# Transformer block: forget-gate attention, pooling, memory cross-attention and gated feed-forward network

A Trainium2 kernel in Tile, and a series of changes to it. Each change is traced through the code, then its result is given.

The kernel runs one transformer block over 2048 tokens: projections, forget-gate attention and pooling, attention to a memory, and a gated feed-forward network. Most matmul operands are split into a high and a low part, and `mm3` adds three products of them in PSUM. In the feed-forward part `gate_up` goes through 22 weight tiles per pass, keeps two sets of three PSUM banks in alternation, and finishes tile `t` in round `t + 1`; `down` is a generator whose first steps `gate_up` issues in its closing round. Semaphores and slots are placed automatically from tile accesses, while `in_order(EN.SP)` keeps the instructions of TensorE and of the SP queue in the order of the code. Intermediate results such as `actd`, `act_sum` and `wsum` pass through DRAM tiles.

## The inputs

The reference program's inputs, by name, type and shape:

~~~text
x: float32 [1, 2048, 1024]
mem: float32 [1, 256, 1024]
g_mix: float32 [1, 1024]
w_in: float32 [1, 1024, 2056]
b_forget: float32 [1, 8]
g_q_fox: float32 [1, 64]
g_k_fox: float32 [1, 64]
w_pool: float32 [1, 4, 128, 128]
pool_scale: float32 [1, 512]
w_out: float32 [1, 1024, 1024]
g_mem_q: float32 [1, 1024]
g_mem_kv: float32 [1, 1024]
w_mem_q: float32 [1, 1024, 512]
w_mem_kv: float32 [1, 1024, 1024]
g_q_mem: float32 [1, 128]
g_k_mem: float32 [1, 128]
w_mem_out: float32 [1, 512, 1024]
g_ffn: float32 [1, 1024]
w_gate_up: float32 [1, 1024, 5632]
w_down: float32 [1, 2816, 1024]
~~~

## The kernel

This version passes the check below. Parts that the changes do not touch are left out, as marked.

~~~python
from contextlib import ExitStack
import concourse.bass as bass
import concourse.tile as tile
from concourse import mybir
from concourse.masks import make_identity
from concourse._compat import with_exitstack
F32 = mybir.dt.float32
F32R = mybir.dt.float32r
AF = mybir.ActivationFunctionType
ALU = mybir.AluOpType
AX = mybir.AxisListType
PSUM = bass.MemoryType.PSUM
DRAM = bass.MemoryType.DRAM
P = 128
S = 2048
D = 1024
KD = D // P
NT = S // P
H = 8
DH = 64
FOXW = H * DH
POOLW = D - FOXW
NG = 4
MEM = 256
MH = 4
MW = MH * P
FF = 2816
NF = FF // P
EPS = 1e-6
BIG = 3.0e38
QKVF = 3 * FOXW + H
ZB = QKVF // 4
@with_exitstack
def block_kernel(ctx: ExitStack, tc: tile.TileContext, x, xT, memT, cols, rows, w_qkvf, w_p, w_pool, w_out,
                 w_mem_q, w_mem_kv, w_mem_out, w_gu, w_down, g_ffn_row, out):
    nc = tc.nc
    EN = mybir.EngineType
    in_order = lambda *more: tc.manual_schedule(engines={EN.PE, *more})
    act, dve, pool, pe, sp = nc.scalar, nc.vector, nc.gpsimd, nc.tensor, nc.sync
    def opened(stack, name, bufs=1, **kw):
        return stack.enter_context(tc.tile_pool(name=name, bufs=bufs, reuse_waits="tile", **kw))
    def f(ap):
        return ap.bitcast(F32)
    def sub_hi(lo, src, hi, eng=None):
        (eng or dve).tensor_tensor(out=lo, in0=src, in1=f(hi), op=ALU.subtract)
    def mm3(ps, st, mv, first, last, goes_on=False):
        (sh, sl), (mh, ml) = st, mv
        pe.matmul(ps, lhsT=sh, rhs=mh, start=first, stop=False, skip_group_check=goes_on)
        pe.matmul(ps, lhsT=sh, rhs=ml, start=False, stop=False, skip_group_check=goes_on)
        pe.matmul(ps, lhsT=sl, rhs=mh, start=False, stop=last, skip_group_check=goes_on)
# ... lines 51 to 59 left out
    colt = cst.tile([P, 32], F32, name="colt")
    sp.dma_start(colt[:], cols)
    rowt = cst.tile([P, 200], F32, name="rowt")
# ... lines 63 to 67 left out
    ident = cst.tile([P, P], F32, name="ident")
    make_identity(nc, ident[:])
    identr = cst.tile([P, P], F32R, name="identr")
    dve.tensor_copy(identr[:], ident[:])
    ones = cst.tile([P, P], F32, name="ones")
    pool.memset(ones[:], 1.0)
    gffn = cst.tile([P, KD], F32, name="gffn")
    sp.dma_start(gffn[:], g_ffn_row.rearrange("(k p) -> p k", p=P))
    mhalf = cst.tile([P, 16], F32, name="mhalf")
    pool.memset(mhalf[:], -0.5)
    gqs = cst.tile([P, 2, DH], F32, name="gqs")
    dve.tensor_scalar(out=gqs[:, 0, :], in0=gqf, scalar1=-(DH ** -0.5), scalar2=None, op0=ALU.mult)
    dve.tensor_copy(gqs[:, 1, :], gkf)
    gqm = cst.tile([P, 1], F32, name="gqm")
    dve.tensor_scalar(out=gqm[:], in0=gq_mem, scalar1=P ** -0.5, scalar2=None, op0=ALU.mult)
    rstd = cst.tile([P, NT], F32, name="rstd")
    fl = cst.tile([P, H, NT], F32, name="fl")
    qkT = [dr.tile([4, P, S], F32, name=f"qkT{n}") for n in range(2 * H // 4)]
    vd = dr.tile([H, P, NT, P], F32, name="vd")
    cd = dr.tile([P, P], F32, name="cd")
    ld = [dr.tile([4, P], F32, name=f"ld{n}") for n in range(4 * H)]
    mkvd = dr.tile([4, P, 1024], F32, name="mkvd")
    catT = [dr.tile([FOXW, 512], F32, name=f"catT{n}") for n in range(4)]
    h1d = [dr.tile([P, D], F32, name=f"h1d{n}") for n in range(NT)]
    h2d = [dr.tile([P, D], F32, name=f"h2d{n}") for n in range(NT)]
    xTk = xT.rearrange("(k p) t -> p k t", p=P)
    B = 256
    hps = ExitStack()
    hpa = opened(hps, "hpa")
    def slab(n, pl=None, dt=F32):
        n = ("qs", "kh", "kl", "cb")[n]
        return (pl or hpa).tile([P, S], dt, tag=n, name=n, bufs=1)
# ... lines 100 to 102 left out
    class Slots:
        def __init__(self, pl, shape, name, n):
            self.pl, self.shape, self.name = pl, shape, name
            self.free = list(range(n))
        def take(self, dt):
            n = self.free.pop(0)
            return n, self.pl.tile(self.shape, dt, tag=f"{self.name}{n}", name=f"{self.name}{n}", bufs=1)
# ... lines 110 to 120 left out
    def x_split(tiles, part=None, qs=range(4)):
        for q in qs:
            n, raw = tiles[q]
            hi = xp.tile([P, 2, B], F32R, tag="xhi", name="xhi", bufs=8)
            act.copy(hi[:], raw[:])
            if part is not None:
                sq = xp.tile([P, 2, B], F32, tag="xsq", name="xsq", bufs=2)[:] if q else part
# ... lines 128 to 135 left out
    def x_part(tiles, k):
        return tuple(t_[:, k % 2] for t_ in tiles[k // 2])
    def x_parts(tiles):
        return tuple(zip(*(x_part(tiles, k) for k in range(KD))))
    def split_gain(hi, lo, raw, gain):
        act.activation(hi, raw, AF.Copy, scale=gain)
        dve.scalar_tensor_tensor(out=lo, in0=raw, scalar=gain, in1=f(hi), op0=ALU.mult, op1=ALU.subtract)
    def split(hi, lo, raw, gain=None, eng=None):
        if gain is None:
            act.copy(hi, raw)
            sub_hi(lo, raw, hi, eng)
        else:
            split_gain(hi, lo, raw, gain)
# ... lines 149 to 152 left out
    HIS = 16
    with ExitStack() as c0:
# ... lines 155 to 157 left out
        def token_sums(part):
            ssp = tpp.tile([P, 2], F32, tag="ss", name="ss", bufs=1)
            for j in range(2):
                for c in range(2):
                    pe.matmul(ssp[:, j:j + 1], lhsT=part[:, c, j * P:(j + 1) * P], rhs=ones[:, 0:1], start=c == 0,
                              stop=c == 1)
            return ssp
        def token_rstd(ssp, outp):
            ms = xp.tile([P, 2], F32, tag="ms", name="ms", bufs=2)
            dve.tensor_copy(ms[:], ssp[:])
            rsqrt(outp, ms[:])
# ... lines 169 to 172 left out
        kv = [[kvp.tile([P, MW], F32, name=f"kv{m}{a}") for a in range(2)] for m in range(2)]
# ... lines 174 to 176 left out
        def w_in_hi(k, dt):
            return wa.tile([P, QKVF], dt, tag=f"wh{k}", name=f"wh{k}", bufs=1)
        def load_kv(k):
            wk[k] = w_in_hi(k, F32)[:, :2 * MW]
            sp.dma_start(wk[k], w_mem_kv[k * P:(k + 1) * P, :])
        def split_kv(k):
            t_ = slab(k % 3, dt=F32R)
            hi, lo = t_[:, :2 * MW], t_[:, 2 * MW:]
            split(hi, lo, wk[k], g_mem_kv[:, k:k + 1])
            return hi, lo
        def load_w_in(k):
            n, raw = wsl.take(F32) if k < KD - 1 else (None, slab(3))
            w_raw[k] = n, raw[:, :QKVF]
            sp.dma_start(w_raw[k][1], w_qkvf[k * P:(k + 1) * P, :])
        def split_w_in(k):
            n, raw = w_raw[k]
            whi[k] = w_in_hi(k, F32R)
            wlo[k] = wsl.take(F32R)[1]
            split(whi[k][:], wlo[k][:], raw, g_mix[:, k:k + 1])
            wsl.free.append(n)
# ... lines 197 to 201 left out
        mpart = xp.tile([P, 2, B], F32, tag="part", name="part", bufs=1)
        mr = cst.tile([P, 2], F32, name="mr")
        for k in range(KD):
# ... lines 205 to 224 left out
            if k == 5:
                part = xp.tile([P, 2, B], F32, tag="part", name="part", bufs=1)
# ... lines 227 to 232 left out
        mks, msk = ([zp.tile([P, MH, P], F32, tag="st", name="mks", bufs=4) for _ in range(2)] for _ in range(2))
# ... lines 234 to 239 left out
        def mem_key_norms():
            for m in range(2):
                act.activation(msk[m][:], mks[m][:], AF.Square)
                ms = zp.tile([P, MH], F32, tag="mkms", name="mkms", bufs=2)
                dve.tensor_reduce(out=ms[:], in_=msk[m][:], axis=AX.X, op=ALU.add)
                rk = zp.tile([P, MH], F32, tag="mkr", name="mkr", bufs=2)
# ... lines 246 to 248 left out
        def mem_keys():
            for m in range(2):
                tp = tpp.tile([P, MH, P], F32, tag="tp", name="tp", bufs=3)
# ... lines 252 to 257 left out
        with ExitStack() as c1:
            zpp = opened(xstack, "zpp", space=PSUM)
            def project(i, j, hs, ls, ns, k_outer=False):
                zps = {n: zpp.tile([P, ZB], F32, tag="z", name="zps", bufs=4) for n in ns}
# ... lines 262 to 266 left out
            def scaled(i, zps):
                z = slab(i % 2)
                for n in zps:
                    act.activation(z[:, n * ZB:(n + 1) * ZB], zps[n][:], AF.Copy, scale=rstd[:, i:i + 1])
                return z
# ... lines 272 to 277 left out
            def normed_heads(i, z):
# ... lines 279 to 288 left out
                ms = zp.tile([P, 2 * H], F32, tag="zms", name="zms", bufs=2)
                dve.tensor_reduce(out=ms[:], in_=qf, axis=AX.X, op=ALU.add)
                rq = zp.tile([P, 2 * H], F32, tag="zrq", name="zrq", bufs=2)
# ... lines 292 to 304 left out
            def to_heads(i, zr, qs):
                for q in qs:
                    st = zp.tile([P, 4, P], F32, tag="st", name="st", bufs=4)
                    tp = tpp.tile([P, 4, P], F32, tag="tp", name="tp", bufs=3)
# ... lines 309 to 314 left out
            def project_p(hs, ls, zs, ks):
                per = NG // len(zs)
                for k, g in ([(k, g) for k in ks for g in range(NG)] if per == 1 else
                             [(k, g) for g in range(NG) for k in ks]):
                    mm3(zs[g // per][:, g % per], (wph[k][:, g * P:(g + 1) * P], wpl[k][:, g * P:(g + 1) * P]),
                        (hs[k], ls[k]), k == 0, k == KD - 1)
            def load_w_p(pl, k):
                wph[k] = pl.tile([P, POOLW], F32R, name=f"wph{k}")
                wpl[k] = pl.tile([P, POOLW], F32R, name=f"wpl{k}")
                w_raw[k] = zp.tile([P, 4, P], F32, tag="st", name="wpr", bufs=4)[:].rearrange("p a c -> p (a c)")
                sp.dma_start(w_raw[k], w_p[k * P:(k + 1) * P, :])
            def split_w_p(k):
                split(wph[k][:], wpl[k][:], w_raw[k], g_mix[:, k:k + 1])
            NPRE = 6
            NB = S // B
            zr, st_ = None, None
            for b in range(NB):
                hs, ls = x_parts(xt)
                for j in range(2):
# ... lines 334 to 356 left out
                    if j == 0:
                        if b + 1 < NB:
                            part = xp.tile([P, 2, B], F32, tag="part", name="part", bufs=1)
# ... lines 360 to 365 left out
            zs = [zpp.tile([P, 2, B], F32, tag="z", name="zp", bufs=4) for _ in range(NG)]
# ... lines 367 to 380 left out
    def load_values(h):
        v = hp.tile([P, NT, P], F32R, tag="v", name="v", bufs=2)
        sp.dma_start(f(v[:]), vd[h])
        return v
# ... lines 385 to 393 left out
    with xstack:
        wq_ = opened(xstack, "wo_pool", side="right")
        pt = opened(xstack, "pt", side="right")
        def load_split(pl, src, name, eng=None):
            hi = pl.tile([P, 512], F32R, name=name + "h")
            lo = pl.tile([P, 512], F32R, name=name + "l")
            raw = zp.tile([P, 4, P], F32, tag="st", name="wr", bufs=4)
# ... lines 401 to 405 left out
        def stat_bcast(b):
            diag = xp.tile([P, 2, B], F32, tag="xsq", name="diag", bufs=2)[:, 0].rearrange("p (j t) -> p j t", j=2)
# ... lines 408 to 410 left out
            rbp = tpp.tile([P, B], F32, tag="ss", name="rb", bufs=1)
            pe.matmul(rbp[:], lhsT=ones[:], rhs=diag, start=True, stop=True)
            rb = xp.tile([P, 2, B], F32, tag="xsq", name="rbs", bufs=2)[:, 0]
            act.copy(rb, rbp[:])
            return rb
        def windows(b, zs, rb, prev):
            pT = pt.tile([P, NG, HIS + B], F32, tag="pT", name="pT", bufs=2)
# ... lines 418 to 426 left out
            mixed = pt.tile([P, NG, B], F32, tag="mixed", name="mixed")
            for st in range(NG):
                sh = 1 << st
                lead = 2 * sh - 1
                nx = pt.tile([P, NG, HIS + B], F32, tag=f"s{st % 2}", name=f"s{st}")
# ... lines 432 to 441 left out
            mxh = pt.tile([P, NG, B], F32R, tag="mxh", name="mxh")
            mxl = pt.tile([P, NG, B], F32R, tag="mxl", name="mxl")
# ... lines 444 to 446 left out
        def pooled(mxh, mxl):
            poh = pt.tile([P, NG, B], F32R, tag="poh", name="poh")
            pol = pt.tile([P, NG, B], F32R, tag="pol", name="pol")
            for i in range(2):
                op = zpp.tile([P, 2, B], F32, tag="z", name="op", bufs=4)
# ... lines 452 to 458 left out
        def out_pool(b, poh, pol):
            for j in range(2):
                i = 2 * b + j
                ts = slice(j * P, (j + 1) * P)
                xr = pt.tile([P, D], F32, tag="xr", name="xr", bufs=4)
                sp.dma_start(xr[:], x[i * P:(i + 1) * P, :])
                for a in range(2):
                    ps = tpp.tile([P, 512], F32, tag="tp", name="oo", bufs=3)
# ... lines 467 to 472 left out
        def cumulated():
            HN = H * NT
            cp = lambda n: pt.tile([P, HN], F32, name=n)
# ... lines 476 to 484 left out
            tots = pt.tile([P, H, NT], F32, name="tots")
            car = pt.tile([P, H, NT], F32, name="car")
            tot = tpp.tile([P, HN], F32, tag="ss", name="tot", bufs=1)
# ... lines 488 to 493 left out
            loc = tpp.tile([P, HN], F32, tag="ss", name="loc", bufs=1)
# ... lines 495 to 497 left out
            ctp = tpp.tile([P, P], F32, tag="ss", name="ctp", bufs=1)
# ... lines 499 to 502 left out
        with in_order():
            prev, mxs, pos, cum = None, {}, {}, cumulated()
            for n in range(NB + 2):
                if n < NB:
# ... lines 507 to 509 left out
                    else:
                        zs = [zpp.tile([P, 2, B], F32, tag="z", name="zp", bufs=4) for _ in range(2)]
# ... lines 512 to 538 left out
    LEAD, LAG = 22, 3
    EX, X2, INV = 7, 2, 2
    BACK, SCALE = 22, 12
    SHARE = 8
# ... lines 543 to 545 left out
    def load_cat(i):
        c = hp.tile([P, NT, P], F32R, tag="v", name="v", bufs=2)
        cats[i] = c[:, :NG], c[:, NG:2 * NG], f(c[:, 2 * NG:3 * NG])
        sp.dma_start(cats[i][2], catT[i // 4][:, i % 4 * P:(i % 4 + 1) * P].rearrange("(k p) t -> p k t", p=P))
    def split_cat(i):
        hi, lo, raw = cats[i]
        dve.tensor_copy(hi, raw)
        sub_hi(lo, raw, hi)
    with ExitStack() as c0:
# ... lines 555 to 560 left out
        def later(n, fn):
            due.append([n, fn])
        def tick():
            for e_ in due:
                e_[0] -= 1
            for e_ in [e_ for e_ in due if e_[0] <= 0]:
                due.remove(e_)
                e_[1]()
        def score_items(unit):
            h, b = unit["u"]
            qs, kh, kl, cb, v = unit["head"]
            unit["l"] = l = tpool.tile([P, 4, 2], F32, tag="l", name="l", bufs=4)
            pool.memset(l[:], 0.0)
            unit["rows"] = []
            for q in range(4):
                i = 4 * b + q
                n = (i + 1) * P
                s = spool.tile([P, 512 * (b + 1)], F32, tag=f"s{b}", name=f"s{b}", bufs=4)
                unit["rows"].append(s)
                cm = hp.tile([P, 512], F32, tag="cm", name="cm", bufs=3)
# ... lines 581 to 583 left out
                mx = tpool.tile([P, 5], F32, tag="mx", name="mx", bufs=8)
                for c in range(b + 1):
# ... lines 586 to 588 left out
                    ps = sps.tile([P, 512], F32, tag="s", name="sps", bufs=3)
                    for a, kk in enumerate((kh, kl)):
                        pe.matmul(ps[:, :wn], lhsT=qs[:, i * P:(i + 1) * P], rhs=kk[:, 512 * c:512 * c + wn],
                                  start=(a == 0), stop=(a == 1))
                    dve.tensor_tensor_reduce(out=s[:, cs], in0=ps[:, :w], in1=(cm[:, :w] if c == b else cb[:, cs]),
                                             scale=1.0, scalar=BIG, op0=ALU.add, op1=ALU.min, accum_out=mx[:, c:c + 1])
                    if c == b:
# ... lines 596 to 599 left out
                        def expo(s=s, l=l, q=q, ng=ng, n=n, g=0):
                            w2 = min(1024, n - 1024 * g)
                            sl = slice(1024 * g, 1024 * g + w2)
                            act.activation(s[:, sl], s[:, sl], AF.Exp, bias=ng, scale=-1.0, accum_out=l[:, q, g:g + 1])
# ... lines 604 to 608 left out
        def inverse(unit):
            h, b = unit["u"]
            l = unit["l"]
            li = tpool.tile([P, 4], F32, tag="li", name="li", bufs=8)
# ... lines 613 to 616 left out
        def inverse_back(unit):
            h, b = unit["u"]
            unit["lb"] = lbs = tpool.tile([DH, 512], F32, tag="lbs", name="lbs", bufs=3)
            sp.dma_start(lbs[:], ld[4 * h + b].rearrange("q t -> (q t)").partition_broadcast(DH))
        def finish(unit, acc):
            h, b = unit["u"]
            fo = tpool.tile([DH, 512], F32, tag="fo", name="fo", bufs=3)
            act.copy(fo[:], acc[DH:, :])
            dve.tensor_tensor(out=fo[:], in0=acc[:DH, :], in1=fo[:], op=ALU.add)
            later(SCALE, lambda: scale(unit, fo))
        def scale(unit, fo):
            h, b = unit["u"]
            pool.tensor_tensor(out=fo[:], in0=fo[:], in1=unit["lb"][:], op=ALU.mult)
            pool.dma_start(catT[b][h * DH:(h + 1) * DH, :], fo[:])
        nchunk = [0]
        def value_items(unit):
            h, b = unit["u"]
            v = unit["head"][4]
            nk = 4 * (b + 1)
            acc = aps.tile([P, 512], F32, tag="acc", name="acc", bufs=2)
            wait = []
            state = dict(n=0)
            def weighted(j, qa, ph, pl):
                for pm in (ph, pl):
                    state["n"] += 1
                    pe.matmul(acc[:, qa * P:], lhsT=v[:, j, :], rhs=pm[:, qa * P:], start=state["n"] == 1,
                              stop=state["n"] == 2 * nk)
            def step(flush=False):
                for e_ in list(wait):
                    e_[0] -= 1
                    if e_[0] < 0 or flush:
                        wait.remove(e_)
                        weighted(*e_[1])
            for j in range(nk):
                q0 = max(0, j - 4 * b)
                qa = min(q0, 2)
                tp = tps.tile([P, 512], F32, tag="tp", name="tp", bufs=3)
                for q in range(q0, 4):
                    pe.transpose(tp[:, q * P:(q + 1) * P], unit["rows"][q][:, j * P:(j + 1) * P], ident[:])
                ph = tpool.tile([P, 512], F32R, tag="ph", name="ph", bufs=5)
                pl = tpool.tile([P, 512], F32R, tag="pl", name="pl", bufs=5)
# ... lines 658 to 663 left out
                if nchunk[0] % SHARE == 0 and 0 < j < nk - 4:
                    lag += 2
                    pf = tpool.tile([P, 512], F32, tag="pf", name="pf", bufs=2)
# ... lines 667 to 675 left out
            def drain():
                step(True)
                finish(unit, acc)
# ... lines 679 to 681 left out
        def halves(pl):
            t_ = [slab(n, pl, F32R) for n in range(4)]
            return [(t_[n // 4][:, n % 4 * 512:(n % 4 + 1) * 512], t_[2 + n // 4][:, n % 4 * 512:(n % 4 + 1) * 512])
                        for n in range(8)]
        def load_w_of():
            parts = halves(hpa)
            for n, (hi, lo) in enumerate(parts):
                wof[n // 2, n % 2] = hi, lo
                def load(n=n, hi=hi, lo=lo):
                    g, a = n // 2, n % 2
                    raw = spool.tile([P, 512], F32, tag="s0", name="wofr", bufs=4)
                    sp.dma_start(raw[:], w_out[g * P:(g + 1) * P, a * 512:(a + 1) * 512])
                    later(14, lambda: split(hi, lo, raw[:], eng=pool))
                later(4 + 4 * n, load)
        def load_w_q():
            parts = halves(hpb)
            for c in range(4):
                raw = spool.tile([P, 1024], F32, tag="s1", name="wqr", bufs=4)
                sp.dma_start(raw[:].rearrange("p (k c) -> p k c", k=2),
                             w_mem_q[c * 2 * P:(c + 1) * 2 * P, :].rearrange("(k p) c -> p k c", p=P))
                for n in range(2 * c, 2 * c + 2):
                    wq[n] = hi, lo = parts[n]
                    job = lambda hi=hi, lo=lo, n=n, v=raw[:, n % 2 * 512:(n % 2 + 1) * 512]: \
                          split(hi, lo, v, g_mem_q[:, n:n + 1])
                    if n < 2:
                        later(8 + 2 * n, job)
                    else:
                        rest.append(job)
        def all_scores():
            for un in units:
                h, b = un["u"]
                if b == 1 and h + 1 < H:
                    heads[h + 1] = (*load_head(h + 1, (hpa, hpb)[(h + 1) % 2]), load_values(h + 1))
                elif h + 1 == H and b == 3:
                    load_w_of()
                un["head"] = heads[h]
                yield from score_items(un)
            load_cat(0)
            later(8, lambda: split_cat(0))
            load_w_q()
        def all_values():
            for un in units:
                yield from value_items(un)
        with in_order(EN.DVE, EN.Activation):
            sg, vg = all_scores(), all_values()
            lead, more = 0, True
            while True:
                if more and lead < LEAD:
                    n = next(sg, None)
                    more = n is not None
                    lead += more
                else:
                    n = next(vg, None)
                    if n is None:
                        break
# ... lines 737 to 752 left out
    FT = 512
    hTd = [dr.tile([KD, P, FT], F32, name=f"hTd{n}") for n in range(S // FT)]
    actd = [[dr.tile([P, FT], F32, name=f"act{t}b{n}") for n in range(S // FT)] for t in range(NF)]
    SLABS = ("x11", "x12", "s2", "s1")
    NK = NF // 2
    wsum = [{f"t{n}": dr.tile([P, FT], F32, name=f"wt{n}k{k}") for n in range(1, 5)} for k in range(NK)]
    act_sum = [[{f"s{n}": dr.tile([P, FT], F32, name=f"as{n}k{k}p{p_}") for n in range(1, 5)} for k in range(NK)]
               for p_ in range(2)]
    late_d = {op: [dr.tile([P, FT], F32, name=f"{op}d{j}") for j in range(4)] for op in ("s3", "s4")}
    ops = {}
    def slab_op(op):
        n = SLABS.index(op)
        hi, lo = (slab(2 * (n % 2) + c, (hpa, hpb)[n // 2], F32R) for c in range(2))
        ops[op] = [(hi[:, j * FT:(j + 1) * FT], lo[:, j * FT:(j + 1) * FT]) for j in range(4)]
    def token_ops(ps_, j, raw, sums, names, eng=dve):
        x = dict(zip(("x11", "x12", "x21", "x22"), raw))
        for n, nm in enumerate(("x11", "x12", "x21", "x22")):
            sp.dma_start(x[nm], hTd[2 * ps_ + n // 2][j + 4 * (n % 2)])
        tt = lambda o, p_, q_, op, e_=dve: e_.tensor_tensor(out=o, in0=p_, in1=q_, op=op)
        put = lambda nm, v: split(*ops[nm][j], v) if nm in names else None
        put("x11", x["x11"])
        put("x12", x["x12"])
        s1, s2 = sums
        tt(s1, x["x21"], x["x22"], ALU.add)
        tt(s2, s1, x["x11"], ALU.subtract)
        put("s2", s2)
        put("s1", s1)
        put("x22", x["x22"])
        tt(x["x21"], x["x11"], x["x21"], ALU.subtract, eng)
        tt(x["x12"], x["x12"], s2, ALU.subtract, eng)
        for nm, v in (("s3", x["x21"]), ("s4", x["x12"])):
            if nm in names:
                put(nm, v)
            else:
                pool.dma_start(late_d[nm][j][:], v)
    LATE = 4
    def turn_normed(i, q, hn, tp):
        for e_ in range(4):
            pe.transpose(tp[:, e_], hn[:, e_ * P:(e_ + 1) * P], ident[:])
        st = hp.tile([P, 4, P], F32, tag="cm", name="hst", bufs=3)
        dve.tensor_tensor(out=st[:], in0=tp[:], in1=gffn[:, q:q + 4].unsqueeze(2).to_broadcast([P, 4, P]), op=ALU.mult)
        pool.dma_start(hTd[i // 4][q:q + 4, :, i % 4 * P:(i % 4 + 1) * P].rearrange("k p t -> p k t"), st[:])
    def raw_in_v(j):
        v = hp.tile([P, 4, FT], F32, tag="v", name="xraw", bufs=2)
        return [v[:, n] for n in range(4)], [hp.tile([P, FT], F32, tag="cm", name="xsum", bufs=3)[:] for _ in range(2)]
    with ExitStack() as c0:
# ... lines 799 to 803 left out
        def h1t(i):
            h1 = tk.tile([P, D], F32, tag="h1", name="h1", bufs=6)
            sp.dma_start(h1[:], h1d[i][:])
            return h1
        h1s = {}
        def load_tile(i):
            h1s[i] = h1t(i)
            for c in (i, i + 1):
                if c < NT and c not in cats:
                    load_cat(c)
                    split_cat(c)
        def out_fox(i, a):
            h1, (hi, lo, _) = h1s[i], cats[i]
            ps = bigp.tile([P, 512], F32, tag="mm", name="mmps", bufs=2)
# ... lines 818 to 821 left out
        def transposed(src, n, hi, lo, gain=None):
            turn(lambda: bigp.tile([P, 4, P], F32, tag="tp", name="tp2", bufs=2), src, n, hi, lo, gain)
        def query(h1):
            junk = tk.tile([P, D], F32, tag="pm", name="junk", bufs=2)
            ms = tk.tile([P, 1], F32, tag="hms", name="hms", bufs=2)
            act.activation(junk[:], h1[:], AF.Square, scale=1.0 / 32.0, accum_out=ms[:])
            r = tk.tile([P, 1], F32, tag="hr", name="hr", bufs=3)
            rsqrt(r[:], ms[:])
            hTh = tq.tile([P, KD, P], F32R, tag="hTh", name="hTh", bufs=1)
            hTl = tq.tile([P, KD, P], F32R, tag="hTl", name="hTl", bufs=1)
# ... lines 832 to 834 left out
        def query_norm(r, hTh, hTl):
            ps = bigp.tile([P, 512], F32, tag="mm", name="mmps", bufs=2)
            for k in range(KD):
                mm3(ps[:], (hTh[:, k], hTl[:, k]), wq[k], k == 0, k == KD - 1)
            mq = hp.tile([P, MH, P], F32, tag="cm", name="mq", bufs=3)
            act.activation(mq[:].rearrange("p h d -> p (h d)"), ps[:], AF.Copy, scale=r[:])
            sq = hp.tile([P, MH, P], F32, tag="cm", name="mqsq", bufs=3)
            act.activation(sq[:], mq[:], AF.Square)
            ms4 = tk.tile([P, MH], F32, tag="ms4", name="ms4", bufs=2)
            dve.tensor_reduce(out=ms4[:], in_=sq[:], axis=AX.X, op=ALU.add)
            r4 = tk.tile([P, MH], F32, tag="r4", name="r4", bufs=2)
# ... lines 846 to 848 left out
        def query_t(mq):
            mqh = tq.tile([P, MH, P], F32R, tag="mqh", name="mqh", bufs=1)
            mql = tq.tile([P, MH, P], F32R, tag="mql", name="mql", bufs=1)
            transposed(mq[:], MH, lambda q: mqh[:], lambda q: mql[:], gqm[:])
            return mqh, mql
        def softmax(mqh, mql):
            sc = bigp.tile([P, MH, MEM], F32, tag="sc", name="scps", bufs=1)
            for h in range(MH):
                mm3(sc[:, h], (mqh[:, h], mql[:, h]), (mkh[:, h], mkl[:, h]), True, True)
            ng = tk.tile([P, MH], F32, tag="ng4", name="ng4", bufs=2)
            dve.tensor_reduce(out=ng[:], in_=sc[:], axis=AX.X, op=ALU.max, negate=True)
            pm = tk.tile([P, MH, MEM], F32, tag="pm", name="pm", bufs=2)
            l4 = tk.tile([P, MH], F32, tag="l4", name="l4", bufs=2)
# ... lines 862 to 866 left out
        def weights_tm(pm, pTh, pTl, j):
            ts = slice(j * P, (j + 1) * P)
            transposed(pm[:].rearrange("p h (m t) -> p (h m) t", m=2), 2 * MH,
                       lambda q: pTh[:].rearrange("p h m t -> p (h m) t")[:, q:q + 4, ts],
                       lambda q: pTl[:].rearrange("p h m t -> p (h m) t")[:, q:q + 4, ts])
        def mem_values(pTh, pTl):
            moh = tk.tile([P, MH, B], F32R, tag="moh", name="moh", bufs=1)
            mol = tk.tile([P, MH, B], F32R, tag="mol", name="mol", bufs=1)
            for h2 in range(2):
                mo = bigp.tile([P, 2, B], F32, tag="mo", name="mops", bufs=2)
# ... lines 877 to 884 left out
        def mem_out(i, h1, mo, a):
            ts = slice((i % 2) * P, (i % 2 + 1) * P)
            as_ = slice(a * 512, (a + 1) * 512)
            ps = bigp.tile([P, 512], F32, tag="mm", name="mmps", bufs=2)
# ... lines 889 to 892 left out
            if a == 1:
# ... lines 894 to 896 left out
                hn = tk.tile([P, D], F32, tag="pm", name="hn", bufs=2)
                ms = tk.tile([P, 1], F32, tag="fms", name="fms", bufs=2)
                act.activation(hn[:], h1[:], AF.Square, scale=1.0 / 32.0, accum_out=ms[:])
                r = tk.tile([P, 1], F32, tag="fr", name="fr", bufs=2)
# ... lines 901 to 904 left out
        def ffn_turn(i):
            hn = hns.pop(i)
            for q in range(0, KD, 4):
                turn_normed(i, q, hn[:, q * P:(q + 4) * P], bigp.tile([P, 4, P], F32, tag="tp", name="tp2", bufs=2))
        with in_order(EN.SP):
# ... lines 910 to 918 left out
            mkv = [mkp.tile([P, 1024], F32R, name=f"mkv{n}") for n in range(4)]
# ... lines 920 to 922 left out
            for n in range(NT + 1):
                if n < NT:
                    mqd[n] = query_norm(*qd.pop(n))
                if n - 5 in hns and n < NT:
                    ffn_turn(n - 5)
                ahead = n < 4
                i = n + 2 if ahead else n + 1
                if i < NT and i not in h1s:
                    load_tile(i)
                    if not ahead:
# ... lines 933 to 937 left out
                elif n < 4:
                    for h in range(2 * n - 4, 2 * n - 2):
                        for a in range(2):
                            wm[h, a] = hi, lo = [w4.tile([P, 512], F32R, name=f"wm{h}{a}{c}") for c in "hl"]
                            raw = hp.tile([P, 512], F32, tag="cm", name="wmr", bufs=3)
                            sp.dma_start(raw[:], w_mem_out[h * P:(h + 1) * P, a * 512:(a + 1) * 512])
                            split(hi[:], lo[:], raw[:])
                i = n - 3
                if i % 2 == 1 and 0 <= i < NT:
                    mod[i // 2] = mem_values(*pts.pop(i // 2))
                i = n - 1
# ... lines 949 to 951 left out
                if 0 <= i < NT:
                    if i % 2 == 0:
                        pts[i // 2] = [tk.tile([P, MH, 2, B], F32R, tag=t, name=t, bufs=1) for t in ("pTh", "pTl")]
# ... lines 955 to 982 left out
    with hps, ExitStack() as c0:
        fb = opened(c0, "ffb")
        fps = opened(c0, "fps", space=PSUM)
        word = lambda: fb.tile([P, FT], F32R, tag="w", name="fw", bufs=16)[:]
        temp = lambda n: fb.tile([P, FT], F32, tag="t", name=n, bufs=14)[:]
        bank = lambda n: fps.tile([P, FT], F32, tag=f"bk{n}", name=f"bk{n}", bufs=1)[:]
        OPS = ("x11", "x12", "s2", "s1", "s3", "s4", "x22")
        def late_ops():
            for op in OPS[4:]:
                ops[op] = [tuple(fb.tile([P, FT], F32R, tag=f"{op}{c}{j}", name=f"{op}{c}{j}", bufs=1)[:]
                                 for c in "hl") for j in range(4)]
        def load_late(op):
            late_raw[op] = [temp("xr") for _ in range(4)]
            for j in range(4):
                sp.dma_start(late_raw[op][j], hTd[1][j + 4] if op == "x22" else late_d[op][j][:])
        def put_late(op):
            for j in range(4):
                split(*ops[op][j], late_raw[op][j])
        late_raw = {}
        def late_tile(i):
            halves = [temp("h2") for _ in range(2)]
            ms = fb.tile([P, 2], F32, tag="fms", name="fms", bufs=2)
            for a, hv in enumerate(halves):
                sp.dma_start(hv, h2d[i][:, a * FT:(a + 1) * FT])
                act.activation(bank(6 + a), hv, AF.Square, scale=1.0 / 32.0, accum_out=ms[:, a:a + 1])
            pool.tensor_tensor(out=ms[:, 0:1], in0=ms[:, 0:1], in1=ms[:, 1:2], op=ALU.add)
            r = fb.tile([P, 1], F32, tag="fr", name="fr", bufs=2)
            rsqrt(r[:], ms[:, 0:1])
            for hv in halves:
                act.activation(hv, hv, AF.Copy, scale=r[:])
            def turns_():
                for a, hv in enumerate(halves):
                    turn_normed(i, 4 * a, hv, bank(6 + a).rearrange("p (k t) -> p k t", k=4))
            return turns_
        def raw_in_t(j):
            raw = fb.tile([P, 4, FT], F32, tag="wd", name="xraw", bufs=1)
            return [raw[:, n] for n in range(4)], [hp.tile([P, FT], F32, tag="cm", name="xsum", bufs=3)[:]
                                                    for _ in range(2)]
        def weight_ops(t):
            raw = hp.tile([P, KD, 2, P], F32, tag="v", name="graw", bufs=2)
            sp.dma_start(raw[:], w_gu[t].rearrange("p (k a c) -> p k a c", k=KD, a=2))
            b = {(kh, a): raw[:, 4 * kh:4 * kh + 4, a] for kh in range(2) for a in range(2)}
            quad = lambda v: v.rearrange("p (k c) -> p k c", k=4)
            sum_ = lambda n: quad(hp.tile([P, FT], F32, tag="cm", name=n, bufs=3)[:])
            w = {}
            def put(nm, v):
                w[nm] = hi, lo = word(), word()
                split(quad(hi), quad(lo), v)
            sub = lambda o, p_, q_: dve.tensor_tensor(out=o, in0=p_, in1=q_, op=ALU.subtract)
            put("b11", b[0, 0])
            put("b21", b[1, 0])
            t1 = sum_("t1")
            sub(t1, b[0, 1], b[0, 0])
            t2 = sum_("t2")
            sub(t2, b[1, 1], t1)
            put("t2", t2)
            put("t1", t1)
            sub(b[0, 1], b[1, 1], b[0, 1])
            put("t3", b[0, 1])
            t4 = sum_("t4")
            sub(t4, b[1, 0], t2)
            put("t4", t4)
            put("b22", b[1, 1])
            return w
        def down_sums(k):
            raw = fb.tile([P, 4, FT], F32, tag="wd", name="wdr", bufs=1)
# ... lines 1049 to 1052 left out
            sub = lambda o, p_, q_: pool.tensor_tensor(out=o, in0=p_, in1=q_, op=ALU.subtract)
            t3 = temp("t3")
            sub(t3, b22, b12)
            sub(b12, b12, b11)
            sub(b22, b22, b12)
            sub(b21, b21, b22)
            for nm, v in (("t3", t3), ("t1", b12), ("t2", b22), ("t4", b21)):
                pool.dma_start(wsum[k][nm][:], v)
        def act_sums(ps_, k, blocks, names):
            to = lambda nm: act_sum[ps_][k][nm]
            for nm in names:
                p_, q_, op = dict(s3=("a11", "a21", ALU.subtract), s1=("a21", "a22", ALU.add),
                                  s2=("s1", "a11", ALU.subtract), s4=("a12", "s2", ALU.subtract))[nm]
                blocks[nm] = temp(nm)
                pool.tensor_tensor(out=blocks[nm], in0=blocks[p_], in1=blocks[q_], op=op)
                pool.dma_start(to(nm)[:], blocks[nm])
        def product(ps, wop, xop, first):
            for j in range(4):
                cs = slice(j * P, (j + 1) * P)
                mm3(ps, (wop[0][:, cs], wop[1][:, cs]), ops_now[xop][j], first and j == 0, j == 3, not first)
        def gate_up(ps_, between, follow, head, turned=0):
            prev = None
            blocks = {}
            for t in range(NF + 1):
                cur = None
                if t < NF:
                    for job in between.get((t, 0), ()):
                        job()
                    w = head if t == 0 and head else weight_ops(t)
                    for job in between.get((t, 1), ()):
                        job()
                    a, b, c = (bank(3 * ((t + turned) % 2) + n) for n in range(3))
                    cur = dict(t=t, w=w, a=a, b=b)
                    product(a, w["b11"], "x11", True)
                    s1 = temp("s1")
                    act.copy(s1, a)
                else:
                    next(follow)
                if prev:
                    k, odd = divmod(prev["t"], 2)
                    product(prev["a"], prev["w"]["t4"], "x22", False)
                    g1 = temp("g1")
                    act.activation(g1, prev["a"], AF.Silu)
                    dve.tensor_tensor(out=prev["s3"], in0=prev["s3"], in1=g1, op=ALU.mult)
                    blocks["a22" if odd else "a21"] = prev["s3"]
                    pool.dma_start(actd[prev["t"]][2 * ps_ + 1][:], prev["s3"])
                    if odd:
                        act_sums(ps_, k, blocks, ("s1", "s2"))
                if cur:
                    product(c, w["b21"], "x12", True)
                    dve.tensor_tensor(out=s1, in0=c, in1=s1, op=ALU.add)
                    act.activation(s1, s1, AF.Silu)
                    cur["s1"] = s1
                else:
                    next(follow)
                if prev:
                    product(prev["b"], prev["w"]["b22"], "s4", False)
                    dve.tensor_tensor(out=prev["s2"], in0=prev["b"], in1=prev["s2"], op=ALU.add)
                    dve.tensor_tensor(out=prev["s2"], in0=prev["s2"], in1=prev["s1"], op=ALU.mult)
                    blocks["a12" if odd else "a11"] = prev["s2"]
                    pool.dma_start(actd[prev["t"]][2 * ps_][:], prev["s2"])
                    act_sums(ps_, k, blocks, ("s4",) if odd else ("s3",))
                if cur:
                    product(a, w["t2"], "s2", False)
                    cur["s2"] = temp("s2")
                    act.copy(cur["s2"], a)
                    product(b, w["t1"], "s1", True)
                    product(a, w["t3"], "s3", False)
                    cur["s3"] = temp("s3")
                    act.copy(cur["s3"], a)
                    dve.tensor_tensor(out=cur["s3"], in0=b, in1=cur["s3"], op=ALU.add)
                prev = cur
        def down(ps_, between):
            X, Y = ((0, 1, 2, 6), (3, 4, 5, 7))[::1 if ps_ == 0 else -1]
            wd = lambda a, odd: lambda k: w_down[a, (2 * k + odd) * P:(2 * k + odd + 1) * P, :]
            ad = lambda half, odd: lambda k: actd[2 * k + odd][2 * ps_ + half][:]
            ws = lambda nm: lambda k: wsum[k][nm][:]
            as_ = lambda nm: lambda k: act_sum[ps_][k][nm][:]
            products = ((ad(0, 0), wd(0, 0), X, True, "11"), (ad(0, 1), wd(0, 1), Y, True, "11"),
                        (as_("s2"), ws("t2"), X, False, "12"), (as_("s1"), ws("t1"), Y, True, "22"),
                        (as_("s3"), ws("t3"), X, False, "22"), (as_("s4"), wd(1, 1), Y, False, "12"),
                        (ad(1, 1), ws("t4"), X, False, "21"))
            outs = {}
            step, raw = 0, None
            for n, (xs, wsrc, banks, begins, to) in enumerate(products):
# ... lines 1138 to 1140 left out
                last = n == len(products) - 1
                place = lambda j: (slice((4 * (2 * ps_ + int(to[0]) - 1) + j) * P, (4 * (2 * ps_ + int(to[0]) - 1) + j + 1) * P),
                                   slice((int(to[1]) - 1) * FT, int(to[1]) * FT))
                def part(j, k, x, w):
                    mm3(ps[j], (x[0][:, j * P:(j + 1) * P], x[1][:, j * P:(j + 1) * P]), w,
                        begins and k == 0, k == NK - 1, not begins)
                def residual(j):
                    o = temp("o")
                    rows_, cs = place(j)
                    sp.dma_start(o, h2d[rows_.start // P][:, cs])
                    return o
                def take(j, fresh):
                    o = outs[to][j]
                    dve.tensor_tensor(out=o, in0=ps[j], in1=o, op=ALU.add)
                    if not fresh or to == "21":
                        rows_, cs = place(j)
                        pool.dma_start(out[rows_, cs], o)
                fresh = to not in outs
                kept = {}
                for k in range(NK):
                    for job in between.get(step, ()):
                        job()
                    if step % 2 == 0:
                        raw = hp.tile([P, 4, FT], F32, tag="v", name="draw", bufs=2)
# ... lines 1165 to 1167 left out
                    sp.dma_start(raw[:, m + 1], wsrc(k))
                    split(*x, raw[:, m])
                    split(*w, raw[:, m + 1])
                    if fresh and k == NK - 3:
                        outs[to] = [residual(j) for j in range(4)]
                    if last and k >= NK - TAIL:
                        kept[k] = x, w
                    else:
# ... lines 1176 to 1185 left out
        TAIL = 3
        with in_order(EN.SP):
            head = weight_ops(0)
            late_ops()
            turns = {}
            early = {(0, 1): [lambda: [load_late(op) for op in ("s3", "x22", "s4")], lambda: put_late("s3"),
                               lambda: put_late("x22")], (1, 1): [lambda: put_late("s4")]}
            for n in range(LATE):
                early[4 + 2 * n, 1] = [lambda n=n: turns.update({n: late_tile(NT - LATE + n)})]
                early[5 + 2 * n, 1] = [lambda n=n: turns.pop(n)()]
            for k in range(NK):
                early.setdefault((2 * k + 1, 0), []).append(lambda k=k: down_sums(k))
            def next_ops(j):
                if j == 0:
                    for op in SLABS:
                        slab_op(op)
                    late_ops()
                token_ops(1, j, *raw_in_t(j), OPS)
            for ps_ in range(2):
                ops_now = dict(ops)
                after = down(ps_, {20 + 14 * j: [lambda j=j: next_ops(j)] for j in range(4)} if ps_ == 0 else {})
                gate_up(ps_, early if ps_ == 0 else {}, after, head if ps_ == 0 else None, ps_)
                for _ in after:
                    pass
def _laid_out(inp):
    import numpy as np
    a = {k: np.asarray(v) for k, v in inp.items()}
    col = lambda v, n: v.reshape(n, P).T
    pinv = np.zeros((NG, 16), np.float32)
    for g in range(NG):
        w = 2 << g
        pinv[g] = np.float32(1.0) / np.minimum(np.arange(16) + 1, w).astype(np.float32)
    w_in = a["w_in"][0]
    gu = a["w_gate_up"][0].reshape(KD, P, 2, NF, P)
    wd = a["w_down"][0]
    cols = [col(a["g_mix"][0], 8), col(a["g_mem_q"][0], 8), col(a["g_mem_kv"][0], 8),
            col(a["pool_scale"][0], 4), col(a["g_q_mem"][0], 1), col(a["g_k_mem"][0], 1), np.zeros((P, 2), np.float32)]
    rows = [a["g_q_fox"][0], a["g_k_fox"][0], a["b_forget"][0], pinv.reshape(-1)]
    arr = {
        "x": a["x"][0], "xT": a["x"][0].T, "memT": a["mem"][0].T,
        "cols": np.concatenate(cols, axis=1), "rows": np.concatenate(rows),
        "w_qkvf": np.concatenate([w_in[:, :3 * FOXW], w_in[:, 3 * FOXW + POOLW:]], axis=1),
        "w_p": w_in[:, 3 * FOXW:3 * FOXW + POOLW],
        "w_pool": a["w_pool"][0], "w_out": a["w_out"][0], "w_mem_q": a["w_mem_q"][0],
        "w_mem_kv": a["w_mem_kv"][0], "w_mem_out": a["w_mem_out"][0],
        "w_gu": gu.transpose(3, 1, 0, 2, 4).reshape(NF, P, KD * 2 * P),
        "w_down": wd.reshape(FF, 2, 512).transpose(1, 0, 2),
        "g_ffn_row": a["g_ffn"][0],
    }
    return {k: np.ascontiguousarray(v) for k, v in arr.items()}
def kernel(**inputs):
# ... lines 1237 to 1240 left out
    for name, a in _laid_out(inputs).items():
        arrays[f"in_{name}_dram"] = a
        args.append(nc.dram_tensor(f"in_{name}_dram", a.shape, mybir.dt.from_np(a.dtype), kind="ExternalInput").ap())
    args.append(nc.dram_tensor("out_0_dram", (S, D), F32, kind="ExternalOutput").ap())
# ... lines 1245 to 1249 left out
~~~

## The check

Each version is built for the chip and then run in the instruction-level simulator with its race detector on. The run must end, and the outputs must be finite and agree with the reference within bounds. A version can fail by a data race (a PSUM bank conflict among them), a semaphore race, a deadlock, NaN or inf, wrong values, a read of memory that it has not written, or a refusal by the build. The simulator fills memory that was never written with NaN and refuses most reads of bytes that still belong to an earlier tile. Tile gives a tile its slot at its first write; tiles of one tag take their slots in the order in which the code first writes them, while other ready work may be reordered; a deadlock over slots is found when the kernel is built.

## Change 1, to the kernel above

~~~diff
--- before.py
+++ after.py
@@ -1103,8 +1103,6 @@
                     dve.tensor_tensor(out=s1, in0=c, in1=s1, op=ALU.add)
                     act.activation(s1, s1, AF.Silu)
                     cur["s1"] = s1
-                else:
-                    next(follow)
                 if prev:
                     product(prev["b"], prev["w"]["b22"], "s4", False)
                     dve.tensor_tensor(out=prev["s2"], in0=prev["b"], in1=prev["s2"], op=ALU.add)
~~~

In the closing round of `gate_up`, where `t` equals `NF`, the second `next(follow)` is dropped, so `down` is advanced once there and the rest of it runs in `for _ in after`. Two things are to be checked: whether every step of `down` is still issued after the `actd` and `act_sum` writes it reads, and whether the banks and `fw` words it takes are released in the new order.

The remaining `next(follow)` keeps its place in round 22, ahead of `product(prev["a"], prev["w"]["t4"], "x22", False)`. `products[0]` reads `ad(0, 0)`, which is `actd[2 * k]` for `k` up to 10, and tile 20 was stored in round 21. All that lies behind the first yield now comes from `for _ in after`, once `gate_up` has returned. By then both `actd[21]` stores and the `act_sums` calls for `s1`, `s2` and `s4` are issued, so these loads follow their stores. The `for` accepts any number of remaining yields.

In round 22 `prev["a"]` and `prev["b"]` lie in banks 3 and 4 in pass 0, and in 0 and 1 in pass 1. `X` is 0, 1, 2, 6 and then 3, 4, 5, 7, clear of both. `Y` shares their banks, but the steps moved back come after both `prev` products, the `Silu` and the add that read them.

The words of `t4` and `b22` hold 4 of 16 slots until those two products, and no `down` step stands between them any more. The last product keeps `TAIL` = 3 steps of four words, 12 of 16.

Verdict: it passes the check.

Result: the version passed the check.

## Change 2, to the kernel above

~~~diff
--- before.py
+++ after.py
@@ -1078,7 +1078,7 @@
                 if t < NF:
                     for job in between.get((t, 0), ()):
                         job()
-                    w = head if t == 0 and head else weight_ops(t)
+                    w = weight_ops(t)
                     for job in between.get((t, 1), ()):
                         job()
                     a, b, c = (bank(3 * ((t + turned) % 2) + n) for n in range(3))
@@ -1204,7 +1204,7 @@
             for ps_ in range(2):
                 ops_now = dict(ops)
                 after = down(ps_, {20 + 14 * j: [lambda j=j: next_ops(j)] for j in range(4)} if ps_ == 0 else {})
-                gate_up(ps_, early if ps_ == 0 else {}, after, head if ps_ == 0 else None, ps_)
+                gate_up(ps_, early if ps_ == 0 else {}, after, ps_)
                 for _ in after:
                     pass
 def _laid_out(inp):
~~~

`gate_up` now calls `weight_ops(t)` for every `t`, and its call passes `ps_` fourth in place of the `head` expression, while the signature and `head = weight_ops(0)` stay. Two things are to be checked: whether the banks set by `turned` in each pass are clear of those `down` opens while `prev` is unfinished, and whether the `fw` words written for `head` return to the 16 slots.

The signature is still `gate_up(ps_, between, follow, head, turned=0)`, so the fourth argument `ps_` binds to `head` and `turned` is 0 in both passes. Tile 21 then takes `bank(3 * (21 % 2) + n)`, which is banks 3, 4 and 5. In pass 0 `X` is 0, 1, 2, 6 and clear of them. In pass 1 `[::1 if ps_ == 0 else -1]` makes `X` 3, 4, 5, 7.

In round 22 of pass 1 the first `next(follow)` opens `X`. Its first matmul needs a slot of `bk3`, and the only one is held by `prev["a"]`. That tile is released after the product on `"x22"` and the `Silu` behind it. TensorE follows the order of the code, so this product waits behind the matmul that waits for its bank. The circle is closed. Behind it `t4` and `b22` keep 4 words and three `down` steps keep 12, so all 16 are taken and the two `draw` slots fill.

The 14 words of `head` are touched only by the copies and subtractions of `split`, and they do return. The deadlock lies in `bk3`.

Verdict: it deadlocks.

Result: the version deadlocked.

~~~text
DeadlockException: Deadlock detected!
Tile draw_24233 (needed by I-24238, InstDMACopy from kernel.py::1167) is waiting for a slot of tag 'v' of pool 'hp' (bufs=2); all of that tag's slots are held by draw_24143, draw_24188.
Tile bk3_24054 (needed by I-24069, InstMatmult from kernel.py::48) is waiting for a slot of tag 'bk3' (without tag= or offset=, a tile's tag is its name) of pool 'fps' (bufs=1); all of that tag's slots are held by bk3_23948.
Tile fw_24166 (needed by I-24172, InstTensorCopy from kernel.py::145) is waiting for a slot of tag 'w' of pool 'ffb' (bufs=16); all of that tag's slots are held by fw_23940, fw_23941, fw_23944, fw_23945, fw_24059, fw_24060, fw_24061, fw_24062, fw_24103, fw_24104, fw_24105, fw_24106, fw_24144, fw_24145, fw_24146, fw_24147.
[cut]
~~~

## Change 3, to the kernel above

~~~diff
--- before.py
+++ after.py
@@ -1015,8 +1015,7 @@
                     turn_normed(i, 4 * a, hv, bank(6 + a).rearrange("p (k t) -> p k t", k=4))
             return turns_
         def raw_in_t(j):
-            raw = fb.tile([P, 4, FT], F32, tag="wd", name="xraw", bufs=1)
-            return [raw[:, n] for n in range(4)], [hp.tile([P, FT], F32, tag="cm", name="xsum", bufs=3)[:]
+            return [temp("xr") for _ in range(4)], [hp.tile([P, FT], F32, tag="cm", name="xsum", bufs=3)[:]
                                                     for _ in range(2)]
         def weight_ops(t):
             raw = hp.tile([P, KD, 2, P], F32, tag="v", name="graw", bufs=2)
@@ -1070,7 +1069,7 @@
             for j in range(4):
                 cs = slice(j * P, (j + 1) * P)
                 mm3(ps, (wop[0][:, cs], wop[1][:, cs]), ops_now[xop][j], first and j == 0, j == 3, not first)
-        def gate_up(ps_, between, follow, head, turned=0):
+        def gate_up(ps_, between, follow, turned=0):
             prev = None
             blocks = {}
             for t in range(NF + 1):
@@ -1078,7 +1077,7 @@
                 if t < NF:
                     for job in between.get((t, 0), ()):
                         job()
-                    w = head if t == 0 and head else weight_ops(t)
+                    w = weight_ops(t)
                     for job in between.get((t, 1), ()):
                         job()
                     a, b, c = (bank(3 * ((t + turned) % 2) + n) for n in range(3))
@@ -1123,7 +1122,7 @@
                     dve.tensor_tensor(out=cur["s3"], in0=b, in1=cur["s3"], op=ALU.add)
                 prev = cur
         def down(ps_, between):
-            X, Y = ((0, 1, 2, 6), (3, 4, 5, 7))[::1 if ps_ == 0 else -1]
+            X, Y = (0, 1, 2, 6), (3, 4, 5, 7)
             wd = lambda a, odd: lambda k: w_down[a, (2 * k + odd) * P:(2 * k + odd + 1) * P, :]
             ad = lambda half, odd: lambda k: actd[2 * k + odd][2 * ps_ + half][:]
             ws = lambda nm: lambda k: wsum[k][nm][:]
@@ -1185,7 +1184,6 @@
             yield
         TAIL = 3
         with in_order(EN.SP):
-            head = weight_ops(0)
             late_ops()
             turns = {}
             early = {(0, 1): [lambda: [load_late(op) for op in ("s3", "x22", "s4")], lambda: put_late("s3"),
@@ -1204,7 +1202,7 @@
             for ps_ in range(2):
                 ops_now = dict(ops)
                 after = down(ps_, {20 + 14 * j: [lambda j=j: next_ops(j)] for j in range(4)} if ps_ == 0 else {})
-                gate_up(ps_, early if ps_ == 0 else {}, after, head if ps_ == 0 else None, ps_)
+                gate_up(ps_, early if ps_ == 0 else {}, after, ps_)
                 for _ in after:
                     pass
 def _laid_out(inp):
~~~

`raw_in_t` takes four `xr` temps instead of the `wd` tile, `head` is removed so that `gate_up` prepares its own first weights, and `down` uses one fixed order of `X` and `Y`. Two things are to be checked: whether tag `t` has slots for `xr` beside the residuals in `outs`, and whether the banks `down` opens first in each pass are clear of `prev["a"]` and `prev["b"]`.

`raw_in_t` is called at steps 20, 34, 48 and 62 of `down` in pass 0. `"11"` is loaded at step 8 and ends with step 21, `"12"` runs from 30 to 65, and `"22"` from 41 to 54. The most residuals beside a job are therefore 8, at step 48. With four `xr` that is 12 of 14 slots, and the readers of `xr` are on ScalarE and VectorE, so tag `t` holds.

The new signature ends in `turned=0` without `head`, so the fourth argument `ps_` is `turned`. Tile 21 takes `bank(3 * ((21 + turned) % 2) + n)`: banks 3, 4, 5 in pass 0, and 0, 1, 2 in pass 1. `X` is now 0, 1, 2, 6 in both passes, which is clear in pass 0 only.

In round 22 of pass 1 `next(follow)` opens `X`, and its first matmul needs the single `bk0` slot. `prev["a"]` holds it until the product on `"x22"` and its `Silu`. TensorE keeps the order of the code, and that product stands behind the waiting matmul. Neither can start, and the kernel deadlocks over `bk0`.

Verdict: it deadlocks.

Result: the version deadlocked.

~~~text
DeadlockException: Deadlock detected!
Tile draw_24208 (needed by I-24213, InstDMACopy from kernel.py::1166) is waiting for a slot of tag 'v' of pool 'hp' (bufs=2); all of that tag's slots are held by draw_24118, draw_24163.
Tile bk0_24029 (needed by I-24044, InstMatmult from kernel.py::48) is waiting for a slot of tag 'bk0' (without tag= or offset=, a tile's tag is its name) of pool 'fps' (bufs=1); all of that tag's slots are held by bk0_23923.
Tile fw_24141 (needed by I-24147, InstTensorCopy from kernel.py::145) is waiting for a slot of tag 'w' of pool 'ffb' (bufs=16); all of that tag's slots are held by fw_23915, fw_23916, fw_23919, fw_23920, fw_24034, fw_24035, fw_24036, fw_24037, fw_24078, fw_24079, fw_24080, fw_24081, fw_24119, fw_24120, fw_24121, fw_24122.
[cut]
~~~

## Change 4, to the kernel above

~~~diff
--- before.py
+++ after.py
@@ -1123,7 +1123,7 @@
                     dve.tensor_tensor(out=cur["s3"], in0=b, in1=cur["s3"], op=ALU.add)
                 prev = cur
         def down(ps_, between):
-            X, Y = ((0, 1, 2, 6), (3, 4, 5, 7))[::1 if ps_ == 0 else -1]
+            X, Y = (0, 1, 2, 6), (3, 4, 5, 7)
             wd = lambda a, odd: lambda k: w_down[a, (2 * k + odd) * P:(2 * k + odd + 1) * P, :]
             ad = lambda half, odd: lambda k: actd[2 * k + odd][2 * ps_ + half][:]
             ws = lambda nm: lambda k: wsum[k][nm][:]
~~~

`down` now takes `X` as banks 0, 1, 2, 6 and `Y` as banks 3, 4, 5, 7 in both passes, where the second pass had them exchanged. Two things are to be checked: whether the sums carried in `X` and `Y` stay whole until `take` reads them, and whether the banks opened at the first `next(follow)` of each pass are clear of those `prev` still needs.

The seven products alternate `X`, `Y`, `X`, `Y`, `X`, `Y`, `X`, and `begins` is true for the first on `X` and for the first two on `Y`. A bank tile is 512 fp32 values, 2 KiB. The Trainium skill's PSUM page states that a starting matmul clears the written bits of its own bank only. The two sets share no bank in either order, so opening `Y` leaves the sums in `X` whole. The change moves no step, so the second start on `Y`, for `"22"`, stands where it stood in the kernel above.

The call of `gate_up` passes `turned` = `ps_`. Tile 21 therefore lies in banks 3, 4, 5 in pass 0, and in 0, 1, 2 in pass 1, since `(21 + 1) % 2` is 0. In pass 0 `X` = 0, 1, 2, 6 is clear. In pass 1 `X` begins with the bank of `prev["a"]`.

There the first `next(follow)` issues a matmul that needs `bk0`, whose one slot `prev["a"]` holds. It is released after the product on `"x22"` and the `Silu`, both later in the code. `in_order` holds TensorE to that order, so the product waits behind the matmul and the matmul waits for the product. Meanwhile 4 words of `prev` and 12 of three `down` steps fill the 16 slots, and loading stops too.

Verdict: it deadlocks.

Result: the version deadlocked.

~~~text
DeadlockException: Deadlock detected!
Tile draw_24196 (needed by I-24201, InstDMACopy from kernel.py::1167) is waiting for a slot of tag 'v' of pool 'hp' (bufs=2); all of that tag's slots are held by draw_24106, draw_24151.
Tile bk0_24017 (needed by I-24032, InstMatmult from kernel.py::48) is waiting for a slot of tag 'bk0' (without tag= or offset=, a tile's tag is its name) of pool 'fps' (bufs=1); all of that tag's slots are held by bk0_23911.
Tile fw_24129 (needed by I-24135, InstTensorCopy from kernel.py::145) is waiting for a slot of tag 'w' of pool 'ffb' (bufs=16); all of that tag's slots are held by fw_23903, fw_23904, fw_23907, fw_23908, fw_24022, fw_24023, fw_24024, fw_24025, fw_24066, fw_24067, fw_24068, fw_24069, fw_24107, fw_24108, fw_24109, fw_24110.
[cut]
~~~
